# A change to a kernel

A Trainium2 kernel in Tile. Each change is traced through the code before it is run; then its result is given, and at the end why.

## The inputs

From the reference program:

~~~python
D_MODEL = 2048
BATCH = 1
SEQ = 256
DEPTH = 1
N_MEM = 256
NORM_EPS = 1e-6
SSD_WIDTH = D_MODEL // 2
SSD_HEAD_DIM = 64
SSD_HEADS = SSD_WIDTH // SSD_HEAD_DIM
SSD_GROUPS = 2
SSD_HEADS_PER_GROUP = SSD_HEADS // SSD_GROUPS
SSD_STATE = 128
SSD_CONV = 4
SSD_CHUNK = 128
SSD_CONV_DIM = SSD_WIDTH + 2 * SSD_GROUPS * SSD_STATE
SSD_IN = SSD_WIDTH + SSD_CONV_DIM + SSD_HEADS
RWKV_WIDTH = D_MODEL - SSD_WIDTH
RWKV_HEAD_DIM = 64
RWKV_HEADS = RWKV_WIDTH // RWKV_HEAD_DIM
RWKV_DECAY_RANK = 96
RWKV_AAA_RANK = 96
RWKV_GATE_RANK = 256
RWKV_IN = 3 * RWKV_WIDTH + RWKV_DECAY_RANK + RWKV_AAA_RANK + RWKV_GATE_RANK
RWKV_LN_EPS = 64e-5
MIX_WIDTH = SSD_WIDTH + RWKV_WIDTH
D_IN = SSD_IN + RWKV_IN
XATTN_HEADS = 4
XATTN_HEAD_DIM = D_MODEL // XATTN_HEADS
D_FF = 4 * D_MODEL
N_Q_HEADS = 16
N_KV_HEADS = 2
HEAD_DIM = 64
Q_PER_KV = N_Q_HEADS // N_KV_HEADS
WINDOW = 128
BLOCK = 128
ATTN_WIDTH = N_Q_HEADS * HEAD_DIM
KV_WIDTH = N_KV_HEADS * HEAD_DIM
SSM_GROUP = 16
def setup_inputs(seed=0):
    out = dict(first_inputs(seed))
    for name, value in second_inputs(seed + 1).items():
        if name != "x":
            out[name + "_2"] = value
    return out
def setup_inputs(seed=0):
    import zlib
    import numpy as np
    out = dict(_drawn_inputs(seed))
    spreads = {}
    factors = {'ssd_conv_b': 5.883,
     'ssd_norm_g': 4.377,
     'rwkv_w2': 6.392,
     'rwkv_a0': 3.647,
     'rwkv_k_k': 4.021,
     'rwkv_k_a': 2.707,
     'rwkv_ln_w': 7.649,
     'rwkv_ln_b': 8.0,
     'norm_x_g': 8.0,
     'norm_mem_g': 8.0,
     'norm_ffn_g': 2.973,
     'attn_norm_g_2': 6.805,
     'b_in_2': 4.392,
     'attn_sinks_2': 17.051,
     'ssm_a_re_2': 64.0,
     'ssm_a_im_2': 30.192,
     'ssm_log_dt_2': 37.48,
     'ssm_b_re_2': 41.376,
     'ssm_b_im_2': 46.216,
     'ssm_c_re_2': 42.456,
     'ssm_c_im_2': 42.584,
     'b_glu_2': 8.0,
     'ffn_norm_g_2': 3.642,
     'conv_b_2': 5.382,
     'final_norm_g_2': 7.755}
    for name, (base, spread) in spreads.items():
        noise = np.random.default_rng([zlib.crc32(name.encode()), seed]).standard_normal(out[name].shape)
        drawn = base * np.exp(spread * noise) if base else spread * noise
        out[name] = __import__('jax').numpy.asarray(drawn.astype(out[name].dtype))
    for name, factor in factors.items():
        out[name] = (out[name] * factor).astype(out[name].dtype)
    return out
~~~

## The kernel

This version passes the check below. Parts that the changes do not touch are left out, as marked.

~~~python
import math
from contextlib import ExitStack
import numpy as np
import concourse.bass as bass
import concourse.tile as tile
from concourse import mybir
from concourse._compat import with_exitstack
F32 = mybir.dt.float32
F32R = mybir.dt.float32r
I32 = mybir.dt.int32
AF = mybir.ActivationFunctionType
ALU = mybir.AluOpType
AX = mybir.AxisListType
P = 128
S = 256
# ... lines 16 to 94 left out
def _consts():
    i = np.arange(P)
    cc = {}
# ... lines 98 to 108 left out
    cc["nslope"] = np.tile(-slopes[None, :], (P, 1))
# ... lines 110 to 116 left out
def host(inputs):
# ... lines 118 to 169 left out
    vec.update(
# ... lines 171 to 177 left out
        ssm_d=_cols(sq["ssm_d_2"]), b_glu=_cols(np.concatenate(bgl)),
# ... lines 179 to 189 left out
    bl = np.zeros((2, P, 4, P), np.float32)
    cl = np.zeros((2, P, 16, 32), np.float32)
    for r, (bn, cn) in enumerate((("ssm_b_re_2", "ssm_c_re_2"), ("ssm_b_im_2", "ssm_c_im_2"))):
        bb, cc = sq[bn], sq[cn]
        for gg in range(32):
            i, e = gg // 2, gg % 2
            bl[r, 32 * (i % 4) + 16 * e:32 * (i % 4) + 16 * e + 16, i // 4, 64 * e:64 * e + 64] = bb[gg].T
            cl[r, 64 * e:64 * e + 64, i, 16 * e:16 * e + 16] = cc[gg].T
    out["s5b"] = np.ascontiguousarray(bl.transpose(1, 0, 2, 3)).reshape(P, -1)
# ... lines 199 to 243 left out
class Net:
    def __init__(self, ctx, tc, io):
# ... lines 246 to 261 left out
        for name, blocks in SEQ:
            allb = _blocks(WIDTHS[name], KDIM[name])[0]
            for b in blocks:
                width, us = allb[b]
                for c0, n, off in us:
                    self.units.append((name, b, width, c0, n, off))
        self.sides, self.nside, self.busy = [], 0, {}
        self.ncell = 0
        self.R, self.C, self.outs = Rows(self), Rows(self), 0
    def banks(self, n, phase):
        if phase != "a":
# ... lines 273 to 279 stand in the diff
        return self.mp.tile([P, S], F32, tag="g", name=name)
    def tm(self, name):
        return self.tp.tile([P, S], F32, tag="tm", name=name, bufs=NTM)
    def t(self, name, dt=F32, shape=(P, S)):
        return self.tp.tile(list(shape), dt, tag="t", name=name)
    def t2(self, name):
        return self.t2p.tile([P, 512], F32, tag="t2", name=name)
    def pair(self, pl, name, dt=F32):
        return pl.tile([P, 2, S], dt, tag="p", name=name)
    def small(self, name, n, kind="s"):
# ... lines 290 to 295 stand in the diff
        return self.tt(o, a, b, ALU.mult, e)
    def add(self, o, a, b, e=None):
        return self.tt(o, a, b, ALU.add, e)
    def sub(self, o, a, b, e=None):
        return self.tt(o, a, b, ALU.subtract, e)
    def stt(self, o, a, s, b, op0, op1):
        return self.nc.vector.scalar_tensor_tensor(o, a, s, b, op0=op0, op1=op1)
    def ts(self, o, a, s1, s2, op0, op1=ALU.bypass, e=None):
        return (e or self.nc.vector).tensor_scalar(o, a, s1, s2, op0=op0, op1=op1)
    def act(self, o, a, f, **k):
        return self.nc.scalar.activation(o, a, f, **k)
    def split(self, src, name, scale=None, pools=None):
# ... lines 308 to 310 left out
        else:
            out = self.pair(pools, name, F32R)
            hi, lo = out[:, 0], out[:, 1]
        if scale is None:
            self.act(hi, src, AF.Copy)
            self.sub(lo, src, hi.bitcast(F32))
        else:
# ... lines 318 to 323 stand in the diff
        mt, keep = self.meter, self.meter.t
        if force and self.sides:
            mt.clk["pe"] = max(mt.now(), min(e[0] for e in self.sides))
        for e in list(self.sides):
# ... lines 328 to 347 left out
            raw = self.rawp.tile([P, 1024], F32, tag="raw", name=f"raw_{dn}_{db}_{dc}")
# ... lines 349 to 357 left out
    def prep(self, between=None):
# ... lines 359 to 363 left out
        raw = self.raws.pop(self.nunit)[:, :m * width]
        wh = self.whp.tile([P, 1024], F32R, tag="wh", name=f"wh_{name}_{b}_{c0}")[:, :m * width]
        wl = self.wlp.tile([P, 1024], F32R, tag="wl", name=f"wl_{name}_{b}_{c0}")[:, :m * width]
        for a, e in self.pieces(self.nunit, m, width):
            self.nc.scalar.copy(wh[:, a:e], raw[:, a:e])
            self.sub(wl[:, a:e], raw[:, a:e], wh[:, a:e].bitcast(F32))
# ... lines 370 to 373 left out
        self.ready.append((name, b, c0, m, v(wh), v(wl), self.meter.t))
    def gemm(self, name, acts, evac, blocks=None, moving_w=False, hook=None):
# ... lines 376 to 379 left out
        for blk in (range(len(widths)) if blocks is None else blocks):
# ... lines 381 to 384 left out
            pss = [self.mmp.tile([P, 512], F32, tag="mm", name=f"mm_{name}_{blk}_{i}") for i in range(nt)]
            for c in range(0, nk, 1024 // width):
# ... lines 387 to 389 left out
                for n in range(nt):
                    s = slice(n * P, (n + 1) * P)
                    for k in range(m):
                        while acts[c + k] is None:
                            self.step(True)
                        pair = not isinstance(acts[c + k], tuple)
                        hi, lo = (acts[c + k][:, 0], acts[c + k][:, 1]) if pair else acts[c + k]
                        first, last = c + k == 0, c + k == nk - 1
# ... lines 398 to 400 left out
                        else:
                            o = pss[n][:, :S]
                            if pair and wide:
                                both = acts[c + k].rearrange("p a n -> p (a n)")
                                ops = ((pss[n], wh[:, k, s], both), (o, wl[:, k, s], hi))
                                if last:
# ... lines 407 to 409 left out
                        for q, (o, a, b) in enumerate(ops):
                            nc.tensor.matmul(o, a, b, start=first and q == 0, stop=last and q == len(ops) - 1)
                    mt.t = mt.now()
                    if c0 + m == nk:
                        if moving_w:
                            evac(blk, n, pss[n])
                        else:
                            o = pss[n][:, :S]
                            if wide:
                                f = self.tm(f"fold{name}{base + n}")
                                self.act(f, pss[n][:, S:], AF.Copy)
# ... lines 421 to 444 left out
    def col_sums(self, acc, name, pt=None):
        pt = self.pst(name) if pt is None else pt
# ... lines 447 to 451 left out
    def bcast(self, col, name, pt=None):
        pt = self.pst(name) if pt is None else pt
        for c in range(2):
            self.nc.tensor.matmul(pt[:, c * P:(c + 1) * P], col[:, c:c + 1].broadcast_to((P, P)), self.ident,
                                  start=True, stop=True)
        return pt[:, :S]
    def rms_col(self, acc, n, eps, name, pt=None, e=None):
        kind = "s" if pt is None else "n"
        pt = self.col_sums(acc, name + "ss") if pt is None else self.col_sums(acc, name, pt)
# ... lines 461 to 463 left out
    def norm_rows(self, acc, n, eps, name, wait=1):
        for _ in range(wait):
            yield
        pt = self.pst(name + "ss") if name == "in" else self.mmp.tile([P, 512], F32, tag="mm", name=name + "ss")
# ... lines 468 to 470 left out
        self.R[name] = self.row(self.C[name], "row_" + name, pt[:, S:])
        yield
    def row(self, col, name, pt=None):
        r = self.rowp.tile([P, S], F32, tag="row", name=name)
        self.act(r, self.bcast(col, name + "b", pt), AF.Copy)
        return r
    def v(self, name, i=0, n=1):
        o = VOFF[name] + i
        return self.vec[:, o:o + n]
    def c(self, name, a=0, b=None):
        o = COFF[name]
        return self.cst[:, o + a:o + (CONSTS[name].shape[1] if b is None else b)]
    def shift_mix(self, ut, mu, i, out, rows=P):
        self.act(out, ut[:rows, 4:260], AF.Copy, scale=self.half["1-" + mu][:rows, i:i + 1])
        self.stt(out, ut[:rows, 3:259], self.v(mu, i)[:rows], out, ALU.mult, ALU.add)
# ... lines 486 to 490 left out
    def rwkv_prep(self, i, ur, uk, uv, qd):
        nc = self.nc
        st = qd[i] = {}
# ... lines 494 to 504 left out
        pt = self.pst(f"wa{i}")
        for a, x in enumerate((self.th, self.pa)):
# ... lines 507 to 519 left out
        sc = self.scp.tile([P, 1], F32, tag="sc", name=f"sc{i}")
        self.sub(sc, cs[:, 0, 64:65], cs[:, 0, 128:129])
        self.sub(sc, sc, cs[:, 1, 64:65])
# ... lines 523 to 526 left out
        self.act(sc, sc, AF.Exp, scale=K0 / 2)
        kq = self.t(f"kq{i}")
        self.act(kq, k, AF.Square, scale=self.v("k_k", i))
        ka, be, al, rh = (self.g(f"{n}{i}") for n in ("ka", "be", "al", "rh"))
        w = lambda a: a.rearrange("p (c t) -> p c t", c=2)
        self.stt(w(al), w(k), self.v("k_k", i), e1[:, :, :P], ALU.mult, ALU.mult)
        self.stt(be, ic, 1.0, e2, ALU.add, ALU.mult)
        self.stt(be, k, self.v("k_k", i), be, ALU.mult, ALU.mult)
        k2 = self.t(f"k2{i}")
        self.ts(k2, ic, -1.0, self.half["k_a"][:, i:i + 1], ALU.add, ALU.mult)
        self.stt(k2, k2, 1.0, k, ALU.add, ALU.mult)
        yield
        pt = self.pst(f"ss{i}")
        for c in range(2):
            nc.tensor.matmul(pt[:, 2 * c:2 * c + 2], kq[:, c * P:(c + 1) * P], self.c("bone2"), start=True, stop=True)
        nn = self.nnp.tile([P, 4], F32, tag="nn", name=f"nn{i}")
        self.ts(nn, pt[:, 0:4], 1e-24, -2.0, ALU.max, ALU.mult)
        nc.vector.reciprocal(nn, nn)
        self.mul(ka, k2, e2)
        self.mul(w(rh), w(r), e1[:, :, 1:])
        q = self.t(f"q{i}")
        self.stt(q, r, self.v("r_k", i), k2, ALU.mult, ALU.mult)
        qh, ql = self.halves(self.t(f"qh{i}", F32R), self.t(f"ql{i}", F32R), q)
        yield
        pb = self.pst(f"pb{i}")
        nc.tensor.matmul(pb[:, :S], self.bones, qh, start=True, stop=False)
        nc.tensor.matmul(pb[:, :S], self.bones, ql, start=False, stop=True)
        bon = self.g(f"bon{i}")
        self.mul(bon, pb[:, :S], v)
        vt = self.g(f"vt{i}")
        for c in range(2):
            nc.tensor.transpose(pb[:, S + c * P:S + (c + 1) * P], v[:, c * P:(c + 1) * P], self.ident)
# ... lines 559 to 573 stand in the diff
        nc = self.nc
        gp = nc.gpsimd
        iv = lambda n: self.ivp.tile([P, 1024], F32, tag="iv", name=f"{n}{qn}")
        Dt = iv("D")
        gp.memset(Dt, 0.0)
        d3 = Dt.rearrange("p (c h) -> p c h", h=32)
        for i in (2 * qn, 2 * qn + 1):
            for h in range(2):
                for q in range(4):
                    s = slice(32 * q, 32 * q + 32)
                    o = (i % 2) * 4 + 2 * h
                    gp.tensor_copy(d3[s, :, o:o + 2].rearrange("p c h -> p h c"),
                                   qd[i]["ga"][h].rearrange("p (c t) -> p c t", c=2)[s, :, 32 * q:32 * q + 32])
# ... lines 587 to 591 left out
        T = self.ivp.tile([P, 256], F32, tag="ivt", name=f"T{qn}", bufs=1)
        nc.sync.dma_start(W, self.io["eye32"])
        w3 = W.rearrange("p (c i) -> p c i", i=32)
        for k in range(31, 0, -1):
            n = 32 - k
            t3 = T[:, :n * k].rearrange("p (c i) -> p c i", i=k)
            self.mul(t3, L[:, 32 * k:32 * k + k].unsqueeze(1).broadcast_to((P, n, k)),
                     w3[:, k:, k:k + 1].broadcast_to((P, n, k)), gp)
# ... lines 600 to 604 left out
        qd["wc"] = Wc.rearrange("p (c h) -> p c h", h=32)
    def rwkv_out(self, i, qd):
        nc = self.nc
        st = qd[i]
        ka, be, al, rh, vt, ga, nn, wc = (
            st["ka"], st["be"], st["al"], st["rh"], st["vt"], st["ga"], st["nn"], qd["wc"])
        hq = (i % 2) * 4
        yt = ka
        h64 = lambda h: slice(64 * h, 64 * h + 64)
        pt = self.pst(f"kt{i}")
        nc.tensor.transpose(pt[:, :P], ka[:, :P], self.ident)
        nc.tensor.transpose(pt[:, P:S], be[:, :P], self.ident)
        kbt = self.gp.tile([P, S], F32, tag="kb", name=f"kbt{i}", bufs=KB)
        self.act(kbt[:, :P], pt[:, :P], AF.Copy)
        self.mul(kbt[:, P:].rearrange("p (h j) -> p h j", h=2), pt[:, P:S].rearrange("p (h j) -> p h j", h=2),
                 nn[:, 0:2].unsqueeze(2).broadcast_to((P, 2, 64)))
        s0 = None
# ... lines 622 to 634 stand in the diff
            yield
            pt = self.pst(f"b{i}{c}")
            if c:
                nc.tensor.matmul(pt[:, :P], al[:, cc], s0, start=True, stop=False)
            for h in range(2):
                nc.tensor.matmul(pt[:, h64(h)], gks[h][:, P:2 * P], vt[:, c * P + 64 * h:c * P + 64 * h + 64],
                                 start=c == 0, stop=c == 0 or h == 1)
            b, z = be[:, cc], al[:, cc]
            self.act(b, pt[:, :P], AF.Copy)
            yield
            for q in range(4):
                rows = slice(32 * q, 32 * q + 32)
                if q:
                    pt = self.pst(f"c{i}{c}{q}")
                    for h in range(2):
                        nc.tensor.matmul(pt[rows, h64(h)], ga[h][:32 * q, c * P + 32 * q:c * P + 32 * q + 32],
                                         z[:32 * q, h64(h)], start=True, stop=True)
                    self.add(b[rows], b[rows], pt[rows, :P])
                    yield
                pt = self.pst(f"z{i}{c}{q}")
                for h in range(2):
                    nc.tensor.matmul(pt[rows, h64(h)], wc[rows, :, hq + 2 * h + c], b[rows, h64(h)], start=True, stop=True)
                nc.vector.tensor_copy(z[rows], pt[rows, :P])
# ... lines 658 to 670 stand in the diff
            for h in range(2):
                o = pt[:, h64(h)]
                nc.tensor.matmul(o, gks[h][:, :P], vt[:, c * P + 64 * h:c * P + 64 * h + 64], start=c == 0, stop=False)
                nc.tensor.matmul(o, gks[h][:, S:3 * P], z[:, h64(h)], start=False, stop=c == 0 or h == 1)
            self.act(yt[:, cc], pt[:, :P], AF.Copy)
            yield
        lo = kbt
# ... lines 678 to 692 left out
        pt = self.pst(f"yT{i}")
        for c in range(2):
            nc.tensor.transpose(pt[:, c * P:(c + 1) * P], yt[:, c * P:(c + 1) * P], self.ident)
        for a in range(2):
            self.hilo(pt[:, S:], [w[:, a * P:(a + 1) * P] for w in lws], self.pg[a], a == 0, a == 1)
        y3, bon = self.t(f"y3{i}"), st["bon"]
# ... lines 699 to 705 left out
    def ssd_conv(self, j, ps, rB):
# ... lines 707 to 710 left out
        for tap in (2, 1, 0):
            self.stt(y, ut[:, 1 + tap:257 + tap], w(tap), y, ALU.mult, ALU.add)
# ... lines 713 to 715 left out
    def silu2(self, o, y):
        self.act(o, y, AF.Tanh)
        self.stt(o, o, 1.0, y, ALU.add, ALU.mult)
    def ssd(self, u0):
        nc = self.nc
        s1 = self.ssdp
        sm = lambda n, k=32: s1.tile([P, k], F32, tag=n, name="ssd_" + n)
        pt = self.pst("dtT")
        for c in range(2):
            nc.tensor.transpose(pt[:, c * P:(c + 1) * P], u0[:, 4 + c * P:4 + (c + 1) * P], self.ident)
        x, e, s, s2, p, dt, da = (sm(n) for n in ("x", "e", "s", "s2", "p", "dt", "da"))
        c2 = lambda a: a.rearrange("p (c h) -> p c h", c=2)
        self.add(c2(x), pt.rearrange("p (c f) -> p c f", c=4)[:, 0:2, 96:112], self.v("dt_bias", 0, 16).unsqueeze(1).broadcast_to((P, 2, 16)))
# ... lines 729 to 735 left out
        for k in range(7, 0, -1):
            self.stt(p, p, 1.0 / (2 * k + 1), s2, ALU.add, ALU.mult)
        self.stt(p, p, 1.0, s, ALU.add, ALU.mult)
        self.ts(x, x, 0.0, None, ALU.max)
        self.stt(dt, p, 2.0, x, ALU.mult, ALU.add)
        a = sm("a", 16)
        self.act(a, self.v("a_log", 0, 16), AF.Exp)
        self.stt(c2(da), c2(dt), -1.0, a.unsqueeze(1).broadcast_to((P, 2, 16)), ALU.mult, ALU.mult)
        yield
        tri = self.c("mk", 0, P)
        pt = self.pst("cs")
        nc.tensor.matmul(pt[:, 0:32], tri, da, start=True, stop=True)
        nc.tensor.matmul(pt[:, 32:48], self.onesf, da[:, 0:16], start=True, stop=True)
        pcs, dte = sm("pcs"), sm("dte", 16)
        self.act(pcs, pt[:, 0:32], AF.Copy)
        self.sub(dte, pt[:, 32:48], pcs[:, 0:16])
        self.act(dte, dte, AF.Exp)
        yield
# ... lines 754 to 763 stand in the diff
        pt = self.pst("cb")
        for g in range(2):
            for c in range(2):
                s = slice(c * P, (c + 1) * P)
                nc.tensor.matmul(pt[:, (2 * g + c) * P:(2 * g + c + 1) * P], bT[g][:, s], cT[g][:, s], start=True, stop=True)
        cb = s1.tile([P, 4, P], F32, tag="cb", name="cbm")
        self.mul(cb, pt.rearrange("p (a b) -> p a b", a=4), tri.unsqueeze(1).broadcast_to((P, 4, P)))
        yield
        pt = self.pst("bt")
        for g in range(2):
            nc.tensor.transpose(pt[:, g * P:(g + 1) * P], bT[g][:, :P], self.ident)
        bt = self.g("btok")
        self.act(bt, pt[:, :S], AF.Copy)
# ... lines 777 to 779 left out
        for j in range(8):
# ... lines 781 to 784 left out
            pt = self.pst(f"xt{j}")
            for c in range(2):
                nc.tensor.transpose(pt[:, c * P:(c + 1) * P], xs[:, c * P:(c + 1) * P], self.ident)
            xd = self.g(f"xd{j}")
            v4 = lambda a: a.rearrange("p (c h f) -> p c h f", c=2, h=2)
            self.mul(v4(xd), v4(pt[:, :S]), dt3[:, :, 2 * j:2 * j + 2].unsqueeze(3).broadcast_to((P, 2, 2, 64)))
            xe = self.t(f"xe{j}")[:, :P]
            self.mul(xe.rearrange("p (h f) -> p h f", h=2), xd[:, :P].rearrange("p (h f) -> p h f", h=2),
# ... lines 793 to 799 stand in the diff
            for h in range(2):
                for c in range(2):
                    hh = 16 * c + 2 * j + h
                    self.act(m[:, 2 * h + c], pb[:, (2 * h + c) * P:(2 * h + c + 1) * P], AF.Relu, scale=-1.0, bias=pcs[:, hh:hh + 1])
            ce = self.t(f"ce{j}").rearrange("p (a b) -> p a b", a=2)
            self.act(ce, pb.rearrange("p (h c l) -> p h c l", h=2, c=2)[:, :, 1], AF.Exp)
            self.act(m, m, AF.Exp, scale=-1.0)
            yield
            self.mul(m.rearrange("p (h c) l -> p h (c l)", h=2), m.rearrange("p (h c) l -> p h (c l)", h=2),
                     cb[:, 2 * g:2 * g + 2].rearrange("p c l -> p (c l)").unsqueeze(1).broadcast_to((P, 2, S)))
            self.mul(ce, ce, cT[g][:, P:].unsqueeze(1).broadcast_to((P, 2, P)))
            ps = self.pst(f"st{j}")
            nc.tensor.matmul(ps[:, :P], bt[:, g * P:(g + 1) * P], xe, start=True, stop=True)
            st = self.t(f"sst{j}")[:, :P]
# ... lines 814 to 824 stand in the diff
            yield
        self.xbc = None
        for g in range(2):
            acc = self.g(f"sacc{g}")
# ... lines 829 to 843 left out
            self.act(rg, self.bcast(col, f"sgb{g}"), AF.Copy)
            for j in range(4 * g, 4 * g + 4):
                self.stt(ys[j], ys[j], self.v("ssd_norm_g", j), rg, ALU.mult, ALU.mult)
# ... lines 847 to 849 left out
    def sq_acc(self, acc, src, first, scale=None, e=None):
        kw = {} if scale is None else {"scale": scale}
        sq = acc if first else self.tm("sq")
        self.act(sq, src, AF.Square, **kw)
        if not first:
            self.add(acc, acc, sq, e)
    def hilo(self, o, a, b, first=True, last=True):
        (ah, al), (bh, bl) = a, b
        for q, (x, y) in enumerate(((ah, bh), (ah, bl), (al, bh))):
            self.nc.tensor.matmul(o, x, y, start=first and q == 0, stop=last and q == 2)
    def halves(self, hi, lo, src):
        self.act(hi, src, AF.Copy)
        self.sub(lo, src, hi.bitcast(F32))
        return hi, lo
    def xattn(self, h):
        nc = self.nc
        scale = 512 ** -0.5
        ks = [self.split(self.kT[4 * h + j], f"ks{h}{j}", pools=self.ap) for j in range(4)]
        yield
        pt = self.pst(f"sc{h}")
        for st in range(2):
            for j in range(4):
                q = [a[:, st * P:(st + 1) * P] for a in self.qT[4 * h + j]]
                self.hilo(pt[:, st * S:(st + 1) * S], q, (ks[j][:, 0], ks[j][:, 1]), j == 0, j == 3)
# ... lines 874 to 876 left out
        p = self.t2(f"p{h}").rearrange("p (a m) -> p a m", a=2)
        for st in range(2):
            self.act(p[:, st], pt[:, st * S:(st + 1) * S], AF.Exp, scale=scale, bias=nb[:, st:st + 1], accum_out=sm[:, st:st + 1])
        nc.vector.reciprocal(rc, sm)
        for st in range(2):
            self.ts(p[:, st], p[:, st], rc[:, st:st + 1], None, ALU.mult)
        yield
        pt = self.pst(f"pT{h}")
        for st in range(2):
            for mt in range(2):
                nc.tensor.transpose(pt[:, mt * S + st * P:mt * S + (st + 1) * P], p[:, st, mt * P:(mt + 1) * P], self.ident)
        ph, pl = self.halves(*(self.t2p.tile([P, 2, S], F32R, tag="t2", name=f"pT{h}{e}") for e in "hl"),
                             pt.rearrange("p (a m) -> p a m", a=2))
        vs = [[self.halves(*(self.tp.tile([P, S], F32R, tag="tm", name=f"vs{h}{mt}{a}{e}", bufs=NTM) for e in "hl"), self.vtok[h][mt][a])
               for a in range(2)] for mt in range(2)]
        yield
        for j in range(0, 4, 2):
            pt = self.pst(f"o{h}{j}")
# ... lines 895 to 901 left out
    def swa(self, i):
        nc = self.nc
        q, kT = self.q2[i], self.k2T
        h64 = lambda h: slice(64 * h, 64 * h + 64)
# ... lines 906 to 917 stand in the diff
        m2 = mx.rearrange("p (b h) -> p b h", b=2)
        skb = sk.unsqueeze(1).broadcast_to((P, 2, 2))
        self.tt(m2, m2, skb, ALU.max)
        self.ts(mx, mx, -1.0, None, ALU.mult)
        self.add(es.rearrange("p (b h) -> p b h", b=2), m2, skb)
        yield
        for b in range(2):
            w = P * (b + 1)
            for h in range(2):
                j = 2 * b + h
                self.act(sc[b][:, h, :w], sc[b][:, h, :w], AF.Exp, bias=mx[:, j:j + 1], accum_out=sm[:, j:j + 1])
# ... lines 929 to 931 left out
        for b in range(2):
            w = P * (b + 1)
            for h in range(2):
                j = 2 * b + h
                self.ts(sc[b][:, h, :w], sc[b][:, h, :w], sm[:, j:j + 1], None, ALU.mult)
        yield
        p0 = self.pst(f"wp0{i}")
        p1 = self.pst(f"wp1{i}")
        for h in range(2):
            nc.tensor.transpose(p0[:, h * P:(h + 1) * P], sc[0][:, h, :P], self.ident)
            for sb in range(2):
                nc.tensor.transpose(p1[:, (2 * sb + h) * P:(2 * sb + h + 1) * P], sc[1][:, h, sb * P:(sb + 1) * P], self.ident)
        t0 = self.t(f"wt0{i}")
        t1 = self.t2(f"wt1{i}").rearrange("p (a m) -> p a m", a=4)
        self.act(t0, p0[:, :S], AF.Copy)
# ... lines 947 to 957 stand in the diff
        if self.ncell % 16 == 0:
            self.cells = self.g(f"cells{self.ncell // 16}")
        o = 16 * (self.ncell % 16)
        self.ncell += 1
        c = self.cells[:, o:o + 16]
        return c if dt == F32 else c.bitcast(dt)
    def exp_exact(self, x):
        T = self.cell
# ... lines 966 to 969 left out
        self.stt(f, k, -0.693359375, xc, ALU.mult, ALU.add)
        self.stt(f, k, 2.12194440054690583e-4, f, ALU.mult, ALU.add)
        self.ts(p, f, 1.0 / 5040, None, ALU.mult)
        for c in (1.0 / 720, 1.0 / 120, 1.0 / 24, 1.0 / 6, 0.5, 1.0):
            self.stt(p, p, c, f, ALU.add, ALU.mult)
# ... lines 975 to 978 left out
        self.sub(k, k, h)
# ... lines 980 to 985 left out
    def s5_setup(self):
        nc = self.nc
        T = self.cell
        are, aim, ldt = self.v("a_re", 0, 16), self.v("a_im", 0, 16), self.v("log_dt", 0, 16)
# ... lines 990 to 999 left out
        self.stt(r, k, -1.5703125, th, ALU.mult, ALU.add)
        self.stt(r, k, -4.837512969970703125e-4, r, ALU.mult, ALU.add)
        self.stt(r, k, -7.549790126404332e-08, r, ALU.mult, ALU.add)
        self.mul(r2, r, r)
        self.ts(sp, r2, 2.7557319e-6, None, ALU.mult)
        for c in (-1.98412698e-4, 8.33333333e-3, -1.66666667e-1):
            self.stt(sp, sp, c, r2, ALU.add, ALU.mult)
        self.stt(sp, sp, 1.0, r, ALU.add, ALU.mult)
        self.ts(cp, r2, -2.7557319e-7, None, ALU.mult)
        for c in (2.48015873e-5, -1.38888889e-3, 4.16666667e-2, -0.5):
            self.stt(cp, cp, c, r2, ALU.add, ALU.mult)
# ... lines 1011 to 1013 left out
        m1, sg, sc, t = T("m1"), T("sg"), T("sc"), T("t")
# ... lines 1015 to 1023 left out
        nc.vector.tensor_copy(sc, kb)
        self.ts(sc, sc, -1.0, 1.0, ALU.mult, ALU.add)
        m0, sn, cn = T("m0"), T("sn"), T("cn")
        self.ts(m0, m1, -1.0, 1.0, ALU.mult, ALU.add)
        for o, a, b, s in ((sn, sp, cp, sg), (cn, cp, sp, sc)):
# ... lines 1029 to 1036 left out
        self.mul(ni, mag, sn)
# ... lines 1038 to 1047 left out
        self.sub(zi, zi, t)
        self.mul(zi, zi, den)
        self.s5mag = self.s5p.tile([P, 16], F32, tag="mag", name="mag")
        nc.vector.tensor_copy(self.s5mag, mag)
        yield
        b16 = lambda a: a.unsqueeze(2).broadcast_to((P, 16, 32))
        w = lambda a: a.rearrange("p (i m) -> p i m", i=16)
        self.czr = self.s5p.tile([P, 16, 32], F32, tag="czr", name="czr")
        self.czi = self.s5p.tile([P, 16, 32], F32, tag="czi", name="czi")
        cr, ci, t2 = self.t2("s5cr"), self.t2("s5ci"), w(self.t2("s5ct"))
        for a, x in enumerate((cr, ci)):
            nc.sync.dma_start(x, self.io["s5c"][:, a * 512:(a + 1) * 512])
        cr, ci = w(cr), w(ci)
        self.mul(self.czr, cr, b16(zr))
        self.mul(t2, ci, b16(zi))
        self.sub(self.czr, self.czr, t2)
        self.mul(self.czi, cr, b16(zi))
        self.mul(t2, ci, b16(zr))
        self.stt(self.czi.rearrange("p i m -> p (i m)"), self.czi.rearrange("p i m -> p (i m)"), -1.0, t2.rearrange("p i m -> p (i m)"),
# ... lines 1067 to 1069 left out
        C, Sn = cn, sn
        for b in range(2):
            c = self.s5p.tile([P, 16, 16], F32, tag=f"ct{b}", name=f"ct{b}")
            s = self.s5p.tile([P, 16, 16], F32, tag=f"st{b}", name=f"st{b}")
# ... lines 1074 to 1076 left out
            while n < 16:
                bc = lambda a: a.unsqueeze(2).broadcast_to((P, 16, n))
                tmp = self.t(f"rt{b}{n}").rearrange("p (i m) -> p i m", i=16)
                o = slice(n, 2 * n)
                self.mul(c[:, :, o], c[:, :, :n], bc(C))
                self.mul(tmp[:, :, :n], s[:, :, :n], bc(Sn))
                self.sub(c[:, :, o], c[:, :, o], tmp[:, :, :n])
# ... lines 1084 to 1089 left out
                self.sub(C2, C2, t)
                self.stt(S2, C, 2.0, Sn, ALU.mult, ALU.mult)
                C, Sn = C2, S2
                n *= 2
            self.tab.append((c, s))
            yield
    def s5_table(self, i):
        gp = self.nc.gpsimd
        (cl, sl), (ch, sh) = self.tab
        lo = lambda a: a[:, i].unsqueeze(1).broadcast_to((P, 16, 16))
        hi = lambda a: a[:, i].unsqueeze(2).broadcast_to((P, 16, 16))
        w = lambda a: a.rearrange("p (a b) -> p a b", a=16)
        tmp = lambda n: self.tm(f"{n}{i}")
        c, s, t = self.g(f"tc{i}"), self.g(f"tsn{i}"), tmp("tt")
        self.mul(w(c), hi(ch), lo(cl), gp)
        self.mul(w(t), hi(sh), lo(sl), gp)
        self.sub(c, c, t, gp)
        t = tmp("tu")
        self.mul(w(s), hi(sh), lo(cl), gp)
        self.mul(w(t), hi(ch), lo(sl), gp)
        self.add(s, s, t, gp)
        return c, s
# ... lines 1112 to 1154 stand in the diff
@with_exitstack
def tile_net(ctx, tc, io, out):
    m = Net(ctx, tc, io)
    nc = m.nc
    pool = lambda name, bufs: ctx.enter_context(tc.tile_pool(name=name, bufs=bufs))
    m.rowp = pool("row", 2)
    m.t2p = pool("t2", T2)
    m.vec = m.cp.tile([P, NVEC], F32, tag="vec", name="vec")
    m.cst = m.cp.tile([P, NCONST], F32, tag="cst", name="cst")
    m.ident = m.c("ident")
# ... lines 1165 to 1174 left out
    m.scp = mpool("sc", 6)
    m.nnp = mpool("nn", 8)
# ... lines 1177 to 1198 left out
    m.act(warm, m.ones, AF.Copy)
    first = lambda: (xs.load(0), nc.sync.dma_start(gmix, io["vec"][:, VOFF["norm_mix_g"]:VOFF["norm_mix_g"] + 16]))
    m.fetch(1, [lambda: xs.load(1), first])
# ... lines 1202 to 1224 left out
    def hook_in(cnt):
        nonlocal ms
        if cnt == 2:
            nc.sync.dma_start(m.cst, io["cst"])
            m.bones = m.cp.tile([P, P], F32R, tag="bones", name="bonesr")
            m.act(m.bones, m.c("bones"), AF.Copy)
# ... lines 1231 to 1249 left out
    def quarter(q, qd):
        while len([1 for i in (2 * q, 2 * q + 1) if "bon" in qd.get(i, {})]) < 2:
# ... lines 1252 to 1254 left out
        yield from m.limited("inv", 1, m.rwkv_inv(q, qd))
        for i in (2 * q, 2 * q + 1):
            m.side(m.limited("out", OL, m.rwkv_out(i, qd)))
    def evac_in(n, ps):
# ... lines 1259 to 1279 left out
        elif kind in "krv":
            us[kind, i] = m.utile(ps, rB, f"u{kind}{i}")
            if kind == "v":
                qd = quarters.setdefault(i // 2, {})
# ... lines 1284 to 1297 left out
    m.kT = [None] * 16
    def evac_k(n, ps):
        m.kT[n] = m.m(f"kT{n}")
# ... lines 1301 to 1326 left out
    def hook_oa(cnt):
        for n in range(2 * cnt, min(2 * cnt + 2, 16)):
            xin[n] = (m.m if n < XM else m.g)(f"xin{n}")
            ins = nc.sync.dma_start(xin[n], io["x"][:, n * S:(n + 1) * S])
# ... lines 1331 to 1341 left out
        nxt[n] = m.split(x[:, n], f"{name}{n}", scale=gvec, pools={"xu": m.ap, "xa": (None, m.mp if n < 8 else None)}.get(name, m.mp))
        for acc, sc in accs:
# ... lines 1344 to 1376 left out
        rr = m.rowp.tile([P, S], F32, tag="row", name="row2sq")
# ... lines 1378 to 1382 left out
    m.s5p = s5ctx.enter_context(tc.tile_pool(name="s5p", bufs=1))
    m.s5b = [m.s5p.tile([P, 2, 4, P], F32R, tag=f"s5b{e}", name=f"s5b{e}") for e in "hl"]
    for a in range(2):
        raw = m.t2(f"s5braw{a}")
        nc.sync.dma_start(raw, io["s5b"][:, a * 512:(a + 1) * 512])
        bh, bl = (b[:, a].rearrange("p i m -> p (i m)") for b in m.s5b)
# ... lines 1389 to 1435 left out
    m.u2, m.q2, m.at2, m.gl = [None] * 4, [None] * 8, [None] * 8, [None] * 4
# ... lines 1437 to 1487 left out
    mg = [None] * 16
# ... lines 1489 to 1491 left out
        mg[n] = m.split(sg[n], f"mg{n}", scale=0.5, pools=m.mp)
# ... lines 1493 to 1495 left out
    m.u2 = m.q2 = m.at2 = m.gl = None
# ... lines 1497 to 1507 left out
    mg = None
# ... lines 1509 to 1548 left out
def kernel(**inputs):
# ... lines 1550 to 1553 left out
    for name, a in host(inputs).items():
        arrays[f"in_{name}_dram"] = a
        io[name] = nc.dram_tensor(f"in_{name}_dram", a.shape, mybir.dt.from_np(a.dtype), kind="ExternalInput").ap()
# ... lines 1557 to 1562 left out
~~~

## The check

Each version is built for the chip and then run in the instruction-level simulator with its race detector on. The run must end, and the outputs must be finite and agree with the reference within bounds. A version can fail by a data race, a semaphore race, a deadlock, NaN or inf, wrong values, a read of memory that it has not written, or a refusal by the build. The simulator fills memory that was never written with NaN and refuses most reads of bytes that still belong to an earlier tile. Tile gives a tile its slot at its first write; tiles of one tag take their slots in the order in which the code first writes them, while other ready work may be reordered; a deadlock over slots is found when the kernel is built. The race detector takes semaphore waits and drains, with what follows from them, as order. Queue order serves between TensorE's matmuls and transposes, except in the row-tile case below; on another engine it does not order a compute instruction's write after an earlier compute instruction's read, whatever the distance. It also counts as data races, when nothing orders them, two engines on one PSUM bank and 32-partition quadrant, reads included; two matmuls from different row tiles of one tiling mode into one bank and quadrant; and two Pool instructions in which different Q7 cores both read or both write the same 16 partitions, the cores being counted from each operand's start partition. A wait on an engine's compute instruction covers its earlier compute instructions. Most reads of SBUF or PSUM bytes last written under another tensor's name are refused, padding included.

## Change 1, to the kernel above

~~~diff
--- before.py
+++ after.py
@@ -273,7 +273,10 @@
             self.bankctx.close()
         self.bankctx = self.ctx.enter_context(ExitStack())
         pool = lambda name, bufs: self.bankctx.enter_context(self.tc.tile_pool(name=name + phase, bufs=bufs, space=bass.MemoryType.PSUM))
-        self.ps, self.mmp = pool("ps", 8 - n), pool("mm", n)
+        if n < 7:
+            self.ps, self.ps2, self.mmp = pool("ps", 6 - n), pool("pd", 1), pool("mm", n)
+        else:
+            self.ps, self.mmp = pool("ps", 8 - n), pool("mm", n)
     def g(self, name, dt=F32, shape=(P, S)):
         return self.gp.tile(list(shape), dt, tag="g", name=name)
     def m(self, name):
@@ -290,6 +293,9 @@
         return self.sp.tile([P, n], F32, tag=f"{kind}{n}", name=name)
     def pst(self, name):
         return self.ps.tile([P, 512], F32, tag="ps", name=name)
+    def pst2(self, name):
+        t = self.ps2.tile([P, 2, 512], F32, tag="pd", name=name)
+        return [t[:, 0], t[:, 1]]
     def tt(self, o, a, b, op, e=None):
         return (e or self.nc.vector).tensor_tensor(o, a, b, op=op)
     def mul(self, o, a, b, e=None):
@@ -318,6 +324,11 @@
             self.act(hi, src, AF.Copy, scale=scale)
             self.stt(lo, src, scale, hi.bitcast(F32), ALU.mult, ALU.subtract)
         return out
+    def beside(self, mms):
+        for n, (o, a, b, first, last) in enumerate(mms):
+            ins = self.nc.tensor.matmul(o, a, b, start=first, stop=last)
+            if n:
+                self.tc.keep_in_program_order(ins)
     def side(self, gen, hop=0.0):
         self.sides.append([self.meter.t, gen, hop])
     def step(self, force=False):
@@ -559,15 +570,13 @@
         self.act(vt, pb[:, S:], AF.Copy)
         yield
         ga = [self.g(f"ga{i}{h}") for h in range(2)]
+        pts = self.pst2(f"gb{i}")
+        rows = [slice(64 * h, 64 * h + 64) for h in range(2)]
+        ch = [slice(c * P, (c + 1) * P) for c in range(2)]
+        self.beside([(pts[h][:, cc], be[rows[h], cc], al[rows[h], cc], True, True) for cc in ch for h in range(2)])
         for h in range(2):
-            pt = self.pst(f"gb{i}{h}")
-            rows = slice(64 * h, 64 * h + 64)
-            for c in range(2):
-                cc = slice(c * P, (c + 1) * P)
-                nc.tensor.matmul(pt[:, cc], be[rows, cc], al[rows, cc], start=True, stop=True)
-            for c in range(2):
-                cc = slice(c * P, (c + 1) * P)
-                self.stt(ga[h][:, cc], pt[:, cc], nn[:, 2 * c + h:2 * c + h + 1], self.c("mk", P), ALU.mult, ALU.mult)
+            for c, cc in enumerate(ch):
+                self.stt(ga[h][:, cc], pts[h][:, cc], nn[:, 2 * c + h:2 * c + h + 1], self.c("mk", P), ALU.mult, ALU.mult)
         st.update(ka=ka, be=be, al=al, rh=rh, vt=vt, ga=ga, bon=bon, sc=sc, nn=nn)
         yield
     def rwkv_inv(self, qn, qd):
@@ -622,13 +631,12 @@
         for c in range(2):
             cc = slice(c * P, (c + 1) * P)
             gks = []
+            pts = self.pst2(f"gkp{i}{c}")
+            self.beside([(pts[h][:, n * P:(n + 1) * P], a[h64(h), cc], b[h64(h), cc], True, True)
+                         for n, (a, b) in enumerate(((ka, rh), (ka, al), (be, rh))) for h in range(2)])
             for h in range(2):
                 gk = self.t2(f"gk{i}{c}{h}")
-                pt = self.pst(f"gkp{i}{c}{h}")
-                r = h64(h)
-                nc.tensor.matmul(pt[:, 0:P], ka[r, cc], rh[r, cc], start=True, stop=True)
-                nc.tensor.matmul(pt[:, P:2 * P], ka[r, cc], al[r, cc], start=True, stop=True)
-                nc.tensor.matmul(pt[:, 2 * P:3 * P], be[r, cc], rh[r, cc], start=True, stop=True)
+                pt = pts[h]
                 self.mul(gk[:, :S], pt[:, :S], self.c("mk"))
                 self.stt(gk[:, S:3 * P], pt[:, S:3 * P], nn[:, 2 * c + h:2 * c + h + 1], self.c("mk", 0, P), ALU.mult, ALU.mult)
                 gks.append(gk)
@@ -658,13 +666,12 @@
                 yield
             if c == 0:
                 pt = self.pst(f"s{i}")
-                for h in range(2):
-                    nc.tensor.matmul(pt[h64(h), :64], kbt[:, h64(h)], vt[:, h64(h)], start=True, stop=False)
-                    nc.tensor.matmul(pt[h64(h), :64], kbt[:, P + 64 * h:P + 64 * h + 64], z[:, h64(h)], start=False, stop=True)
+                nc.tensor.matmul(pt[:, :P], kbt[:, P:], z, start=True, stop=False)
+                nc.tensor.matmul(pt[:, :P], kbt[:, :P], vt[:, :P], start=False, stop=True)
                 s0 = self.t(f"s0{i}")[:, :P]
                 nc.gpsimd.memset(s0, 0.0)
                 for h in range(2):
-                    self.ts(s0[h64(h), h64(h)], pt[h64(h), :64], st["sc"][h64(h)], None, ALU.mult)
+                    self.ts(s0[h64(h), h64(h)], pt[h64(h), h64(h)], st["sc"][h64(h)], None, ALU.mult)
             pt = self.pst(f"y{i}{c}")
             if c:
                 nc.tensor.matmul(pt[:, :P], rh[:, cc], s0, start=True, stop=False)
@@ -754,10 +761,12 @@
         pt = self.pst("csT")
         for c in range(2):
             nc.tensor.transpose(pt[:16, c * P:(c + 1) * P], pcs[:, 16 * c:16 * c + 16], self.ident)
-        csh, csl, one = (s1.tile([16, k], F32R, tag=n, name="ssd_" + n) for n, k in (("csh", S), ("csl", S), ("one", 16)))
-        self.act(csh, pt[:16, :S], AF.Copy)
-        self.sub(csl, pt[:16, :S], csh.bitcast(F32))
-        self.act(one, self.ident[:16, :16], AF.Copy)
+        csh, csl, one = (s1.tile([P, k], F32R, tag=n, name="ssd_" + n) for n, k in (("csh", S), ("csl", S), ("one", 16)))
+        nc.gpsimd.memset(csh.bitcast(F32), 0.0)
+        nc.gpsimd.memset(csl.bitcast(F32), 0.0)
+        self.act(csh[:16], pt[:16, :S], AF.Copy)
+        self.sub(csl[:16], pt[:16, :S], csh[:16].bitcast(F32))
+        self.act(one, self.ident[:, :16], AF.Copy)
         while len(self.xbc) < 4:
             yield
         bT, cT = self.xbc[0:2], self.xbc[2:4]
@@ -793,7 +802,7 @@
                      dte3[:, 2 * j:2 * j + 2].unsqueeze(2).broadcast_to((P, 2, 64)))
             pb = self.pst(f"bc{j}")
             for h in range(2):
-                row = one[:, 2 * j + h:2 * j + h + 1].broadcast_to((16, P))
+                row = one[:, 2 * j + h:2 * j + h + 1].broadcast_to((P, P))
                 nc.tensor.matmul(pb[:, h * S:(h + 1) * S], row, csh, start=True, stop=False)
                 nc.tensor.matmul(pb[:, h * S:(h + 1) * S], row, csl, start=False, stop=True)
             m = self.t2(f"m{j}").rearrange("p (a b) -> p a b", a=4)
@@ -814,11 +823,10 @@
             self.act(st, ps[:, :P], AF.Copy)
             yield
             py = self.pst(f"ys{j}")
-            for h in range(2):
-                f = slice(64 * h, 64 * h + 64)
-                nc.tensor.matmul(py[f, :P], xd[:, 64 * h:64 * h + 64], m[:, 2 * h], start=True, stop=True)
-                nc.tensor.matmul(py[f, P:S], xd[:, P + 64 * h:P + 64 * h + 64], m[:, 2 * h + 1], start=True, stop=False)
-                nc.tensor.matmul(py[f, P:S], st[:, f], ce[:, h], start=False, stop=True)
+            fs = [slice(64 * h, 64 * h + 64) for h in range(2)]
+            self.beside([(py[f, P:S], st[:, f], ce[:, h], True, False) for h, f in enumerate(fs)]
+                        + [(py[f, P:S], xd[:, P + 64 * h:P + 64 * h + 64], m[:, 2 * h + 1], False, True) for h, f in enumerate(fs)]
+                        + [(py[f, :P], xd[:, f], m[:, 2 * h], True, True) for h, f in enumerate(fs)])
             y = xs
             self.stt(y, xs, self.v("ssd_d", j), py[:, :S], ALU.mult, ALU.add)
             ys.append(y)
@@ -906,12 +914,13 @@
         mx, sm, es = (self.small(f"w{n}{i}", 4) for n in ("mx", "sm", "es"))
         sk = self.v("sinks", 0, 16).rearrange("p (h i) -> p h i", h=2)[:, :, i]
         sc = [self.t2(f"wsc{i}{b}").rearrange("p (a m) -> p a m", a=2) for b in range(2)]
+        pts = self.pst2(f"ws{i}")
+        self.beside([(pts[h][:, P * b:P * b + P * (b + 1)], q[h64(h), b * P:(b + 1) * P], kT[h64(h), :P * (b + 1)], True, True)
+                     for b in range(2) for h in range(2)])
         for h in range(2):
-            pt = self.pst(f"ws{i}{h}")
             for b in range(2):
                 w = P * (b + 1)
-                o = pt[:, P * b:P * b + w]
-                nc.tensor.matmul(o, q[h64(h), b * P:(b + 1) * P], kT[h64(h), :w], start=True, stop=True)
+                o = pts[h][:, P * b:P * b + w]
                 self.stt(sc[b][:, h, :w], self.c("dist", S - w, S), self.c("nslope", i + 8 * h, i + 8 * h + 1), o, ALU.mult, ALU.add)
         for b in range(2):
             nc.vector.tensor_reduce(mx[:, 2 * b:2 * b + 2], sc[b][:, :, :P * (b + 1)], axis=AX.X, op=ALU.max)
@@ -947,11 +956,9 @@
         self.act(t1, p1.rearrange("p (a m) -> p a m", a=4), AF.Copy)
         yield
         pt = self.pst(f"wo{i}")
-        for h in range(2):
-            f = h64(h)
-            nc.tensor.matmul(pt[f, :P], self.v2[:, f], t0[:, h * P:(h + 1) * P], start=True, stop=True)
-            nc.tensor.matmul(pt[f, P:S], self.v2[:, f], t1[:, h], start=True, stop=False)
-            nc.tensor.matmul(pt[f, P:S], self.v2[:, P + 64 * h:P + 64 * h + 64], t1[:, 2 + h], start=False, stop=True)
+        self.beside([(pt[h64(h), P:S], self.v2[:, h64(h)], t1[:, h], True, False) for h in range(2)]
+                    + [(pt[h64(h), P:S], self.v2[:, P + 64 * h:P + 64 * h + 64], t1[:, 2 + h], False, True) for h in range(2)]
+                    + [(pt[h64(h), :P], self.v2[:, h64(h)], t0[:, h * P:(h + 1) * P], True, True) for h in range(2)])
         self.at2[i] = self.split(pt[:, :S], f"at{i}")
         yield
     def cell(self, name, dt=F32):
@@ -1112,43 +1119,46 @@
     def s5(self):
         nc = self.nc
         nxt = self.s5_table(0)
+        b2 = lambda a: a.broadcast_to((P, 2, S))
+        pair = lambda a: a.rearrange("p (a t) -> p a t", a=2)
         for qd in range(4):
             uh, ul = self.split(self.u2[qd], f"u2s{qd}")
             bh, bl = self.s5b
-            py = self.pst(f"py{qd}")
-            for e in range(4):
-                i = 4 * qd + e
-                rows = slice(32 * e, 32 * e + 32)
-                pt = self.pst(f"bu{i}")
-                for a in range(2):
-                    for q, (b, u) in enumerate(((bl, uh), (bh, ul), (bh, uh))):
-                        nc.tensor.matmul(pt[:, a * S:(a + 1) * S], b[rows, a, qd], u[rows], start=q == 0, stop=q == 2)
-                w = pt.rearrange("p (a t) -> p a t", a=2)
-                ct, sn = (a.unsqueeze(1) for a in nxt)
-                nxt = self.s5_table(i + 1) if i < 15 else None
-                b2 = lambda a: a.broadcast_to((P, 2, S))
-                t1 = self.t2(f"r1_{i}").rearrange("p (a t) -> p a t", a=2)
-                t2 = self.t2(f"r2_{i}").rearrange("p (a t) -> p a t", a=2)
-                self.mul(t1, w, b2(ct))
-                self.mul(t2, w, b2(sn))
-                self.add(t1[:, 0], t1[:, 0], t2[:, 1])
-                self.sub(t1[:, 1], t1[:, 1], t2[:, 0])
-                xi = self.t2(f"xi_{i}").rearrange("p (a t) -> p a t", a=2)
-                mg = self.s5mag[:, i:i + 1].broadcast_to((P, S))
-                for a in range(2):
-                    nc.vector.tensor_tensor_scan(xi[:, a], mg, t1[:, a], 0.0, op0=ALU.mult, op1=ALU.add)
+            y = self.t(f"s5y{qd}")
+            for e0 in (0, 2):
+                rot = []
+                pts = self.pst2(f"bu{4 * qd + e0}")
+                rows = [slice(32 * e, 32 * e + 32) for e in (e0, e0 + 1)]
+                self.beside([(pts[d][:, a * S:(a + 1) * S], b[rows[d], a, qd], u[rows[d]], n == 0, n == 2)
+                             for a in range(2) for n, (b, u) in enumerate(((bl, uh), (bh, ul), (bh, uh))) for d in range(2)])
+                for d in range(2):
+                    i = 4 * qd + e0 + d
+                    w = pair(pts[d])
+                    ct, sn = (a.unsqueeze(1) for a in nxt)
+                    nxt = self.s5_table(i + 1) if i < 15 else None
+                    t1, t2 = pair(self.t2(f"r1_{i}")), pair(self.t2(f"r2_{i}"))
+                    self.mul(t1, w, b2(ct))
+                    self.mul(t2, w, b2(sn))
+                    self.add(t1[:, 0], t1[:, 0], t2[:, 1])
+                    self.sub(t1[:, 1], t1[:, 1], t2[:, 0])
+                    xi = pair(self.t2(f"xi_{i}"))
+                    mg = self.s5mag[:, i:i + 1].broadcast_to((P, S))
+                    for a in range(2):
+                        nc.vector.tensor_tensor_scan(xi[:, a], mg, t1[:, a], 0.0, op0=ALU.mult, op1=ALU.add)
+                    yield
+                    t1, t2 = pair(self.t2(f"q1_{i}")), pair(self.t2(f"q2_{i}"))
+                    self.mul(t1, xi, b2(ct))
+                    self.mul(t2, xi, b2(sn))
+                    self.sub(t1[:, 0], t1[:, 0], t2[:, 1])
+                    self.add(t1[:, 1], t1[:, 1], t2[:, 0])
+                    rot.append(t1)
+                    yield
+                py = self.pst(f"py{qd}{e0}")
+                self.beside([(py[32 * e:32 * e + 32, :S], cz[:, 4 * qd + e], rot[e - e0][:, a], a == 1, a == 0)
+                             for a, cz in ((1, self.czi), (0, self.czr)) for e in (e0 + 1, e0)])
+                r = slice(32 * e0, 32 * e0 + 64)
+                self.stt(y[r], self.u2[qd][r], self.v("ssm_d", qd)[r], py[r, :S], ALU.mult, ALU.add)
                 yield
-                t1 = self.t2(f"q1_{i}").rearrange("p (a t) -> p a t", a=2)
-                t2 = self.t2(f"q2_{i}").rearrange("p (a t) -> p a t", a=2)
-                self.mul(t1, xi, b2(ct))
-                self.mul(t2, xi, b2(sn))
-                self.sub(t1[:, 0], t1[:, 0], t2[:, 1])
-                self.add(t1[:, 1], t1[:, 1], t2[:, 0])
-                nc.tensor.matmul(py[rows, :S], self.czr[:, i], t1[:, 0], start=True, stop=False)
-                nc.tensor.matmul(py[rows, :S], self.czi[:, i], t1[:, 1], start=False, stop=True)
-                yield
-            y = self.t(f"s5y{qd}")
-            self.stt(y, self.u2[qd], self.v("ssm_d", qd), py[:, :S], ALU.mult, ALU.add)
             self.act(y, y, AF.Gelu)
             self.gl[qd] = self.split(y, f"gl{qd}")
             yield
~~~

### Trace

1. Hunks in order.
 - `banks`: for n < 7 the PSUM pools become `ps` 6-n, `pd` 1 and `mm` n.
 - `pst2`: a [P, 2, 512] F32 tile, tag `pd`, returned as two slices.
 - `beside`: matmuls in list order, each after the first passed to `keep_in_program_order`.
 - `rwkv_prep` (gb) and `rwkv_out` (gkp): head products go into the two halves of a `pd` tile.
 - The state `s{i}`: two full 128x128 matmuls, with the diagonal blocks read.
 - `ssd`: csh, csl and one grow to 128 partitions, with two Pool memsets.
 - ssd `ys` and swa `wo`: the same products in another order.
 - swa `ws`: a `pd` tile.
 - `s5`: pairs of groups share one `pd` tile; `py` is per pair; y is written in halves.

2. Bank sum. One `pd` tile is 2*512*4 = 4096 bytes per partition, two banks. With n = 4: ps 2 + pd 2 + mm 4 = 8. With n = 2: 4 + 2 + 2 = 8. Slice `t[:, 0]` fills one 2 KiB bank and `t[:, 1]` the next, so no matmul output spans banks. The n passed per phase is in left-out lines, as is whether an n >= 7 phase calls `pst2`.

3. Row tiles, gb. Trip (c=0,h=0): be rows 0-63 into bank A, columns 0-127. (c=0,h=1): rows 64-127 into bank B. (c=1,h=0): bank A, columns 128-255. Each bank receives only one row tile. The second start clears bits, not data, in a bank whose first product is complete. The `stt` for h, c reads `pts[h][:, cc]` with scalar column 2c+h, as before. Correct.

4. gkp. n = 0, 1, 2 with pairs (ka,rh), (ka,al), (be,rh) land at columns 0, 128, 256, matching the old three. `pt = pts[h]` feeds the same `mul` and `stt`. All reads of the tile are traced before the next yield, so this `pd` tile is not held across a yield.

5. State product. The old block h was kbt[:,64h..]^T vt[:,64h..] + kbt[:,P+64h..]^T z[:,64h..]. The full product at [h64, h64] has exactly these terms. Could z be incomplete? At c == 0 the q loop has run to 3 and written z rows 96-127 by `tensor_copy(z[rows], ...)`. Off-diagonal blocks of s0 still come from the memset. Values hold.

6. ssd broadcast. `one` is ident[:, :16]: row k, column k is 1 for k < 16, and rows 16-127 are zero. The moving csh rows 16-127 are zero from `memset(csh.bitcast(F32), 0.0)`, so 0*0 adds nothing and no NaN enters. The act to csh[:16] follows the memset as a tracked overlapping write. All operands are SBUF on Pool, which is legal. Space: a [16,k] tile already reserved its bytes on all partitions, so nothing grows. Whether a builder check objects to an F32 view of zeros feeding an F32R matmul is not printed; the Trainium skill does not say.

7. ssd `ys`. The list is: start (py[f,P:S]) for h=0 and h=1, accumulate for both, then the :P group with start. Does h=1's start clear h=0's bits? The Trainium skill's PSUM page puts the zero region at bank times quadrants written; h=0 covers quadrants 0-1, h=1 quadrants 2-3. The later :P start clears bits over a finished P:S sum. Both contract over 128 rows, so there is one row tile. `wo` has the same shape and closes the same way.

8. swa `ws`. b=0 writes columns 0-127, b=1 columns 128-383, each head in its own bank. The `stt` reads the same ranges, into sc[0] and sc[1], which have tag `t2`. The reads follow with no yield, so swa itself does not hold the slot long.

9. s5 values. Rows 32e and 32(e+1) go to pts[0] and pts[1]; for each a, n = 0,1,2 accumulates bl*uh, bh*ul, bh*uh at column a*S. a=1's start comes after a=0's group is complete. `py`: czi with start for e0+1 and e0, then czr with stop; each e owns a quadrant. rot[e-e0] picks the right tile. y halves cover 0-63 and 64-127 before Gelu. Arithmetic holds.

10. s5 lifetimes. `pts = self.pst2(f"bu{...}")` is written before d = 0, but `w = pair(pts[d])` for d = 1 is read by `self.mul(t1, w, b2(ct))` only after two yields of d = 0. Pool `pd` has one buffer. Can another generator ask for `pd` in that window? swa does, `self.pst2(f"ws{i}")`, in the same bank phase if it runs beside s5. The launching lines are left out, but both are generators and m.u2, m.q2, m.at2 and m.gl are created and dropped together, which points to overlap.

11. Follow that interleaving. Code order: bu0 matmuls; d=0's r1_0, r2_0, xi_0; yield; swa: ws matmuls, then `stt(sc[b]...)`; s5 resumes: q1_0, q2_0; yield; d=1: r1_1 and r2_1 from pts[1]. The ws matmul needs the `pd` slot, released only after the muls writing r1_1 and r2_1. Could those muls be hoisted ahead? r1_1 is tag `t2`; so is sc[0], first written earlier in code. Tiles of one tag get their first writes in code order, so r1_1 waits for sc[0], sc[0] waits for the ws matmul, and that waits for r1_1. The cycle is closed whatever T2 is. Before the change, bu and ws used separate `ps` slots with bu read in its own step, so no such cycle existed.

12. How wide is the window? A pair has five yields, two of them with the tile half read; there are eight pairs. Eight swa heads starting during s5 would be likely to land in one. Only a launch order keeping them apart avoids it.

13. Other slot pressure: q1 of d=0 stays live through d=1, so s5 holds four `t2` tiles at a time (q1_0, xi_1, q1_1, q2_1) against three before. swa adds sc[0], sc[1], t1. `ps` also shrinks by two while swa holds p0 and p1 together. T2 and n are unseen; both press the same way.

14. Weighing. Values, banks, row tiles and zero regions all close. The one fault found is the single `pd` slot held over yields in s5 while swa requests it, giving a slot cycle found at build. It depends on the hidden launch of swa beside s5, which is probable. The forecast is a deadlock, with a pass remaining possible if the two never interleave in that window.

Verdict before the run: it deadlocks (chance of passing: 42 in 100).

### Result

The version deadlocked.

~~~text
DeadlockException: Deadlock detected!
Tile ws0_19841 (needed by I-19842, InstMatmult from kernel.py::223) is waiting for a slot of tag 'pd' of pool 'pdb' (bufs=1); all of that tag's slots are held by bu0_19804.
Tile tt6_21104 (needed by I-21106, InstTensorTensor from kernel.py::223) is waiting for a slot of tag 'tm' of pool 'tmp' (bufs=8); all of that tag's slots are held by tt2_20129, tt3_20370, tt4_20609, tt5_20860, tu2_20133, tu3_20374, tu4_20613, tu5_20864.
Tile mm_w_in2_3_1_20180 (needed by I-20189, InstMatmult from kernel.py::223) is waiting for a slot of tag 'mm' of pool 'mmb' (bufs=5); all of that tag's slots are held by mm_w_in2_2_0_19779, mm_w_in2_2_1_19780, mm_w_in2_2_2_19781, mm_w_in2_2_3_19782, mm_w_in2_3_0_20179.
Tile wh_w_in2_3_8_20250 (needed by I-20252, InstTensorCopy from kernel.py::223) is waiting for a slot of tag 'wh' of pool 'wh' (bufs=4); all of that tag's slots are held by wh_w_in2_3_0_20065, wh_w_in2_3_2_20114, wh_w_in2_3_4_20175, wh_w_in2_3_6_20220.
Tile raw_w_in2_3_14_20284 (needed by I-20285, InstDMACopy from kernel.py::362) is waiting for a slot of tag 'raw' of pool 'raw' (bufs=3); all of that tag's slots are held by raw_w_in2_3_10_20218, raw_w_in2_3_12_20248, raw_w_in2_3_8_20173.
If the tiles on a line above must be live at the same time, raise bufs= for their tag or give some of them another tag.
  line 1568, in kernel: with tile.TileContext(nc, schedule_with_timeline_sim=True) as tc:
~~~

## Trying a fix

Steps 10 and 11 found it: `ws0_19841` waits for `pd` in pool `pdb` (bufs=1), held by `bu0_19804` across s5's yields. Both halves must be read before yielding. Pool `mmb` has 5 buffers, leaving `ps` one, so swa's `p0` and `p1` must be sequential too.

~~~diff
--- before.py
+++ after.py
@@ -946,12 +946,13 @@
         yield
         p0 = self.pst(f"wp0{i}")
+        for h in range(2):
+            nc.tensor.transpose(p0[:, h * P:(h + 1) * P], sc[0][:, h, :P], self.ident)
+        t0 = self.t(f"wt0{i}")
+        self.act(t0, p0[:, :S], AF.Copy)
         p1 = self.pst(f"wp1{i}")
         for h in range(2):
-            nc.tensor.transpose(p0[:, h * P:(h + 1) * P], sc[0][:, h, :P], self.ident)
             for sb in range(2):
                 nc.tensor.transpose(p1[:, (2 * sb + h) * P:(2 * sb + h + 1) * P], sc[1][:, h, sb * P:(sb + 1) * P], self.ident)
-        t0 = self.t(f"wt0{i}")
         t1 = self.t2(f"wt1{i}").rearrange("p (a m) -> p a m", a=4)
-        self.act(t0, p0[:, :S], AF.Copy)
         self.act(t1, p1.rearrange("p (a m) -> p a m", a=4), AF.Copy)
         yield
@@ -1127,5 +1128,5 @@
             y = self.t(f"s5y{qd}")
             for e0 in (0, 2):
-                rot = []
+                rot, tabs = [], []
                 pts = self.pst2(f"bu{4 * qd + e0}")
                 rows = [slice(32 * e, 32 * e + 32) for e in (e0, e0 + 1)]
@@ -1136,5 +1137,7 @@
                     w = pair(pts[d])
                     ct, sn = (a.unsqueeze(1) for a in nxt)
-                    nxt = self.s5_table(i + 1) if i < 15 else None
+                    tabs.append((ct, sn))
+                    if d == 0:
+                        nxt = self.s5_table(i + 1)
                     t1, t2 = pair(self.t2(f"r1_{i}")), pair(self.t2(f"r2_{i}"))
                     self.mul(t1, w, b2(ct))
@@ -1146,11 +1149,15 @@
                     for a in range(2):
                         nc.vector.tensor_tensor_scan(xi[:, a], mg, t1[:, a], 0.0, op0=ALU.mult, op1=ALU.add)
-                    yield
-                    t1, t2 = pair(self.t2(f"q1_{i}")), pair(self.t2(f"q2_{i}"))
-                    self.mul(t1, xi, b2(ct))
+                    rot.append(xi)
+                yield
+                for d, (ct, sn) in enumerate(tabs):
+                    i = 4 * qd + e0 + d
+                    xi, t2 = rot[d], pair(self.t2(f"q2_{i}"))
                     self.mul(t2, xi, b2(sn))
-                    self.sub(t1[:, 0], t1[:, 0], t2[:, 1])
-                    self.add(t1[:, 1], t1[:, 1], t2[:, 0])
-                    rot.append(t1)
+                    self.mul(xi, xi, b2(ct))
+                    self.sub(xi[:, 0], xi[:, 0], t2[:, 1])
+                    self.add(xi[:, 1], xi[:, 1], t2[:, 0])
+                    if d == 0:
+                        nxt = self.s5_table(i + 2) if i < 14 else None
                     yield
                 py = self.pst(f"py{qd}{e0}")
~~~

Both halves of each `bu` tile are now consumed before s5 yields, so `ws` no longer waits on code behind it. Rotating in place keeps the `t2` peak at three, and the later table prefetch keeps four table tiles live. One `ps` buffer now rotates without overlap in swa. The remaining risks are two `xi` tiles and `y` held across yields with unseen pool sizes, and ordering or race faults that the deadlock hid. Chance of passing: 72 in 100.

The patched version passed the check.

The patched version, which reads both `bu` halves before a yield, is free of the deadlock in the check; it was not run on a chip. "must be sequential too" is false: `p0`'s second transpose needs nothing from `p1` and may be ordered ahead. The need for the `swa` hunk and the in-place rotation is not shown. Given up: one of the five yields of a pair, and no yield now lies between the scans of its two groups.

## Why change 1 failed

The deciding rule comes from the stated check: tiles of one tag are first written in code order, and a cycle over slots is found at build. So the only slot of a tag is never freed when the last read of its tile is traced after another generator's request for that tag and in turn waits for something that needs the requested tile. Here that read first writes a tile of a tag both generators share. Before the change, `bu` was a `ps` tile read in its own step. The message does not name `t2`, but its numbers bear out the return path: `tt2_20129` belongs to the table that s5 asks for just before it reads the second half of `bu0`, so that read was traced after `ws0_19841`. Its result `r1_1` is a `t2` tile, and so is `sc[0]`, which is first written from `ws0` and earlier in code order.

On a chip. The build stops while the instructions are being ordered, so no program exists and nothing reaches a chip.

The trace in hindsight. The forecast was right. Steps 10 and 11 decided it. Step 12 is false in "Eight swa heads": there are eight `swa` calls of two heads each, sixteen heads by `N_Q_HEADS = 16`. Its five yields per pair, two with `pts[1]` unread, hold.

Step 10 inferred from printed names that `swa` runs beside `s5`; the result settles that it does. Step 2 left n open; the message gives n = 5, so `ps` has one buffer in this phase. Step 13's clause that `swa` holds `p0` and `p1` together is therefore true of the code order only: with one slot the second tile waits until the first is released. Whether its `t2` pressure would have been a fault alone is not shown, since the patched version also lowers that peak. Step 6's doubt about zeros viewed as F32 is closed by the patched version passing with those lines unchanged.

To carry over. When PSUM tiles are merged into one tile of a tag with few slots that generators share, look at each read of it traced after a yield at which another generator can request that tag. Where the tag has one slot, such a read is safe only if nothing it waits for needs the requested tile; the order of first writes within another shared tag counts as such a wait.
